# A change to a kernel

A Trainium2 kernel in Tile. Each change is traced through the code before it is run; then its result is given, and at the end why.

## The inputs

From the reference program:

~~~python
D_MODEL = 1024
BATCH = 1
SEQ = 1024
DEPTH = 1
N_META = 16
BLOCK = 128
META_PAD = BLOCK - N_META
RET_HEADS = 4
RET_DK = D_MODEL // 8
RET_DV = D_MODEL // 4
DIFF_HEADS = 8
DIFF_HD = D_MODEL // 16
DIFF_VD = 2 * DIFF_HD
CONV_WIDTH = D_MODEL
CONV_K = 3
N_BRANCH = 3
BRANCH_W = D_MODEL
D_FF = 4 * D_MODEL
EPS = 1e-6
NEG_INF = -1e30
IN_WIDTHS = (RET_HEADS * RET_DK, RET_HEADS * RET_DK, RET_HEADS * RET_DV, RET_HEADS * RET_DV,
             2 * DIFF_HEADS * DIFF_HD, 2 * DIFF_HEADS * DIFF_HD, DIFF_HEADS * DIFF_VD,
             CONV_WIDTH, CONV_WIDTH, CONV_WIDTH, N_BRANCH * D_MODEL)
D_IN = sum(IN_WIDTHS)
kernel_name = "hybrid_retention_diffattn_shortconv_block"
_drawn_inputs = setup_inputs
def setup_inputs(seed: int = 0) -> dict:
    key = jax.random.key(seed)
    ks = jax.random.split(key, 13)
    nrm = jax.random.normal
    f32 = jnp.float32
    return {
        "x": nrm(ks[0], (BATCH, SEQ, D_MODEL), f32),
        "meta_tokens": nrm(ks[1], (N_META, D_MODEL), f32),
        "norm1_w": 1.0 + 0.02 * nrm(ks[2], (DEPTH, D_MODEL), f32),
        "w_in": nrm(ks[3], (DEPTH, D_MODEL, D_IN), f32) * D_MODEL ** -0.5,
        "conv_w": nrm(ks[4], (DEPTH, CONV_K, CONV_WIDTH), f32) * CONV_K ** -0.5,
        "diff_lambda": 0.1 * nrm(ks[5], (DEPTH, 4, DIFF_HD), f32),
        "diff_subln_w": 1.0 + 0.02 * nrm(ks[6], (DEPTH, DIFF_VD), f32),
        "w_branch": nrm(ks[7], (DEPTH, N_BRANCH, BRANCH_W, D_MODEL), f32) * BRANCH_W ** -0.5,
        "w_out": nrm(ks[8], (DEPTH, D_MODEL, D_MODEL), f32) * D_MODEL ** -0.5,
        "norm2_w": 1.0 + 0.02 * nrm(ks[9], (DEPTH, D_MODEL), f32),
        "w_up": nrm(ks[10], (DEPTH, D_MODEL, D_FF), f32) * D_MODEL ** -0.5,
        "w_down": nrm(ks[11], (DEPTH, D_FF, D_MODEL), f32) * D_FF ** -0.5,
        "final_norm_w": 1.0 + 0.02 * nrm(ks[12], (D_MODEL,), f32),
    }
def setup_inputs(seed=0):
    import zlib
    import numpy as np
    out = dict(_drawn_inputs(seed))
    spreads = {}
    factors = {'diff_subln_w': 7.148, 'norm2_w': 3.545, 'final_norm_w': 2.875}
    for name, (base, spread) in spreads.items():
        noise = np.random.default_rng([zlib.crc32(name.encode()), seed]).standard_normal(out[name].shape)
        drawn = base * np.exp(spread * noise) if base else spread * noise
        out[name] = __import__('jax').numpy.asarray(drawn.astype(out[name].dtype))
    for name, factor in factors.items():
        out[name] = (out[name] * factor).astype(out[name].dtype)
    return out
~~~

## The kernel

This version passes the check below.

~~~python
import math
from contextlib import ExitStack, nullcontext
import numpy as np
import concourse.bacc as bacc
import concourse.bass as bass
import concourse.tile as tile
from concourse import mybir
from concourse._compat import with_exitstack
from concourse.bass_utils import run_bass_kernel_spmd
F32 = mybir.dt.float32
F32R = mybir.dt.float32r
I32 = mybir.dt.int32
AF = mybir.ActivationFunctionType
ALU = mybir.AluOpType
P = 128
D = 1024
SEQ = 1024
META = 16
T = SEQ + META
KT = D // P
FF = 4 * D
EPS = 1e-6
NEG = -1e30
LAM_INIT = 0.8 - 0.6 * math.exp(-0.3 * 0)
RH = 4
DH = 8
G_RQ, G_RK, G_RV, G_RG = 0, 4, 8, 16
G_DQ, G_DK, G_DV = 24, 32, 40
G_CB, G_CC, G_CX, G_GATE = 48, 56, 64, 72
CH_ALL = ((0, 348), (348, 346), (694, 346))
CH_TOK = ((META, 512), (META + 512, 512))
CH_CONV = ((META - 2, 342), (META + 340, 342), (META + 682, 342))
V_N1, V_N2, V_FN, V_CONV, V_SUB = 0, 8, 16, 24, 48
R_GK, R_KD, R_KM, R_S, R_S2 = 0, 4, 8, 12, 16
C_Z, C_ID, C_MASK, C_RT = 0, T, T + P, T + 2 * P
C_W = T + 2 * P + 20
SLOTS = {"H": 16, "A": 6, "Q": 4, "B": 4, "S": 2, "C": 8, "t2": 7, "R": 1}
PSB = {"mm": 3, "s": 2, "t": 2, "o": 1}
TCK = dict(schedule_with_timeline_sim=True)
TURNS = ("mm", "s", "t", "mm", "s", "t", "mm")
LOE = (0, 1)
SQP = (2,)
SQL = 0
VL = 2
HP = 0
LAG = 1
POOLF = ((1, 2, 3, 5, 6, 7), (1, 3, 5, 7), (1, 5))
TAIL = ((0, 512), (512, 256), (768, 256))
ATT_WAITS = (0, 0, 1, 1, 1, 2, 2, 2, 1, 1, 2, 2)
RET_WAITS = (2, 1, 2, 1, 2, 1, 2, 1, 2)
def split_cols(n):
    k = max(1, -(-n // 512))
    out, c = [], 0
    for i in range(k):
        w = -(-(n - c) // (k - i))
        w += w % 2
        w = min(w, n - c)
        out.append((c, w))
        c += w
    return out
@with_exitstack
def trunk_kernel(ctx: ExitStack, tc, x, w_in, w_branch, w_out, w_up, w_down, vecs, lam_in, consts, y):
    nc = tc.nc
    PSUM = bass.MemoryType.PSUM
    cp = ctx.enter_context(tc.tile_pool(name="cp", bufs=1))
    wp = ctx.enter_context(tc.tile_pool(name="wp", bufs=3))
    sp = ctx.enter_context(tc.tile_pool(name="sp", bufs=1))
    sm = ctx.enter_context(tc.tile_pool(name="sm", bufs=6))
    ps = ctx.enter_context(tc.tile_pool(name="ps", bufs=1, space=PSUM))
    dp = ctx.enter_context(tc.tile_pool(name="dp", bufs=1, space=bass.MemoryType.DRAM))
    uid = [0]
    def slot(tag, shape, dt=F32):
        uid[0] += 1
        return sp.tile(shape, dt, tag=tag, bufs=SLOTS[tag], name=f"{tag}{uid[0]}")
    def bank(tag):
        uid[0] += 1
        return ps.tile([P, 512], F32, tag=tag, bufs=PSB[tag], name=f"p{tag}{uid[0]}")
    def small(shape, tag, dt=F32, bufs=4):
        uid[0] += 1
        return sm.tile(shape, dt, tag=tag, bufs=bufs, name=f"{tag}{uid[0]}")
    def dram(shape):
        uid[0] += 1
        return dp.tile(shape, F32, tag=f"d{uid[0]}", name=f"d{uid[0]}")
    v = nc.vector
    a = nc.scalar
    def f32(ap):
        return ap.bitcast(F32)
    cst = cp.tile([P, C_W], F32, name="cst")
    vec = cp.tile([P, 49], F32, name="vec")
    onesr = cp.tile([P, P], F32R, name="onesr")
    epst = cp.tile([P, 1], F32, name="epst")
    wsub = cp.tile([P, 1], F32, name="wsub")
    nlam = cp.tile([P, 1], F32, name="nlam")
    ma = [cp.tile([96, 256], F32R, name=f"ma{i}") for i in range(1)]
    vm = [cp.tile([96, P], F32R, name=f"vm{i}") for i in range(2)]
    ident = cst[:, C_ID:C_ID + P]
    mask = cst[:, C_MASK:C_MASK + P]
    zb = cst[:, C_Z:C_Z + T]
    def rt(col, h, n=P):
        return cst[0:n, C_RT + col + h:C_RT + col + h + 1]
    with tc.high_priority():
        a.preload_act_table_set("natural_log_exp_and_others")
    v.memset(epst, EPS)
    ones = f32(onesr)
    v.memset(ones, 1.0)
    for t in ma + vm:
        v.memset(f32(t), 0.0)
    def split(src, hi, lo, eng=None):
        a.copy(out=hi, in_=src)
        (eng or v).tensor_tensor(out=lo, in0=src, in1=f32(hi), op=ALU.subtract)
    HW = D // 2
    def weights(src, tag=None, lo_eng=nc.gpsimd):
        out = []
        with tc.high_priority():
            for z in range(2):
                uid[0] += 1
                raw = wp.tile([P, HW], F32, tag="raw", name=f"raw{uid[0]}")
                nc.sync.dma_start(out=raw, in_=src[:, z * HW:(z + 1) * HW])
                if tag is None:
                    hi = wp.tile([P, HW], F32R, tag="whi", name=f"whi{uid[0]}")
                    lo = wp.tile([P, HW], F32R, tag="wlo", name=f"wlo{uid[0]}")
                else:
                    both = slot(tag, [P, 2, HW], F32R)
                    hi, lo = both[:, 0], both[:, 1]
                split(raw, hi, lo, lo_eng)
                out.append((hi, lo))
        return out
    def kstep(pt, wt, xs, i, c0, w, start, stop):
        hi, lo = wt[i // 4]
        s = slice((i % 4) * P, (i % 4 + 1) * P)
        xh, xl = xs[i]
        nc.tensor.matmul(pt, lhsT=hi[:, s], rhs=xh[:, c0:c0 + w], start=start, stop=False)
        nc.tensor.matmul(pt, lhsT=hi[:, s], rhs=xl[:, c0:c0 + w], start=False, stop=False)
        nc.tensor.matmul(pt, lhsT=lo[:, s], rhs=xh[:, c0:c0 + w], start=False, stop=stop)
    turns = ["mm"]
    spin = [0]
    def next_bank():
        spin[0] += 1
        return bank(turns[spin[0] % len(turns)])
    def gemm(wt, xs, c0, w):
        pt = next_bank()[:, 0:w]
        n = len(xs)
        for i in range(n):
            kstep(pt, wt, xs, i, c0, w, i == 0, i == n - 1)
        return pt
    def gemm2(wt, xs):
        pts = [next_bank() for _ in range(2)]
        n = len(xs)
        for i in range(n):
            for j in range(2):
                kstep(pts[j], wt, xs, i, j * 512, 512, i == 0, i == n - 1)
        return pts
    def rstd_from(ssq, n, r, u):
        a.activation(out=r, in_=ssq, func=AF.Ln, scale=1.0 / n, bias=epst)
        a.activation(out=r, in_=r, func=AF.Exp, scale=-0.5)
        v.scalar_tensor_tensor(out=u, in0=ssq, scalar=n * EPS, in1=r, op0=ALU.add, op1=ALU.mult)
        v.scalar_tensor_tensor(out=u, in0=u, scalar=-0.5 / n, in1=r, op0=ALU.mult, op1=ALU.mult)
        v.scalar_tensor_tensor(out=r, in0=u, scalar=1.5, in1=r, op0=ALU.add, op1=ALU.mult)
        return r
    def split_scaled(src, scale, hi, lo):
        a.activation(out=hi, in_=src, func=AF.Copy, scale=scale)
        v.scalar_tensor_tensor(out=lo, in0=src, scalar=scale, in1=f32(hi), op0=ALU.mult, op1=ALU.subtract)
    xr = [slot("C", [P, T]) for _ in range(KT)]
    def load_x(ks):
        with tc.high_priority():
            for k in ks:
                nc.sync.dma_start(out=xr[k], in_=x[:, k, :])
    H = [(slot("H", [P, T], F32R), slot("H", [P, T], F32R)) for _ in range(KT)]
    R = slot("R", [P, T])
    def first_groups(g0, g1):
        load_x(range(0, 1))
        with tc.high_priority():
            nc.sync.dma_start(out=vec, in_=vecs)
        wts = [weights(w_in[g0], lo_eng=nc.vector if LOE[0] else nc.gpsimd)]
        load_x(range(1, 3))
        wts.append(weights(w_in[g1], lo_eng=nc.vector if LOE[1] else nc.gpsimd))
        load_x(range(3, KT))
        pts = [[bank("mm") for _ in range(3)], [bank("s"), bank("s"), bank("t")]]
        def step(j, i):
            for (c0, w), pt in zip(CH_ALL, pts[j]):
                kstep(pt[:, 0:w], wts[j], H, i, c0, w, i == 0, i == KT - 1)
        def squares(k):
            a.activation(out=xr[k], in_=xr[k], func=AF.Square)
            if 0 < k < KT - 1:
                (nc.gpsimd if k in SQP else v).tensor_tensor(out=xr[0], in0=xr[0], in1=xr[k], op=ALU.add)
        for k in range(KT):
            split_scaled(xr[k], vec[:, V_N1 + k:V_N1 + k + 1], H[k][0], H[k][1])
            step(0, k)
            if k >= VL:
                step(1, k - VL)
            if k >= SQL:
                squares(k - SQL)
        for k in range(KT - SQL, KT):
            squares(k)
        for (c0, w), tag in zip(CH_ALL, ("o", "t", "o")):
            c = slice(c0, c0 + w)
            ssq = bank(tag)[:, 0:w]
            v.tensor_tensor(out=xr[0][:, c], in0=xr[0][:, c], in1=xr[KT - 1][:, c], op=ALU.add)
            nc.tensor.matmul(ssq, lhsT=ones, rhs=xr[0][:, c], start=True, stop=True)
            with tc.high_priority() if HP > 1 else nullcontext():
                rstd_from(ssq, D, R[:, c], slot("t2", [P, w]))
        for k in range(KT - VL, KT):
            step(1, k)
        return [[pt[:, 0:w] for (c0, w), pt in zip(CH_ALL, pp)] for pp in pts]
    def scaled(out, pt, c0, w):
        v.tensor_tensor(out=out, in0=pt, in1=R[:, c0:c0 + w], op=ALU.mult)
    def lambdas():
        lamt = slot("t2", [P, 320])
        nc.sync.dma_start(out=lamt[:, 0:256], in_=lam_in)
        lp = lamt[:, 256:320]
        ls = small([P, 4], "ls", bufs=1)
        for i in range(2):
            v.tensor_tensor(out=lp, in0=lamt[:, i * 128:i * 128 + 64], in1=lamt[:, i * 128 + 64:i * 128 + 128], op=ALU.mult)
            v.tensor_reduce(out=ls[:, i:i + 1], in_=lp, axis=mybir.AxisListType.X, op=ALU.add)
        a.activation(out=ls[:, 2:4], in_=ls[:, 0:2], func=AF.Exp)
        v.tensor_tensor(out=nlam, in0=ls[:, 3:4], in1=ls[:, 2:3], op=ALU.subtract)
        v.tensor_scalar(out=nlam, in0=nlam, scalar1=-LAM_INIT, scalar2=None, op0=ALU.add)
        v.tensor_scalar(out=wsub, in0=vec[:, V_SUB:V_SUB + 1], scalar1=1.0 - LAM_INIT, scalar2=None, op0=ALU.mult)
    dT = [dram([P, SEQ]) for _ in range(KT)]
    cT = [dram([P, SEQ]) for _ in range(KT)]
    rT = [dram([P, SEQ]) for _ in range(KT)]
    def meta_stack(dst, src, first, scale=None):
        n = src.shape[-1]
        hi_rows = (0, 64) if first else (0, 32)
        lo_row = 32 if first else 64
        for r0 in hi_rows:
            if scale is None:
                a.copy(out=dst[r0:r0 + META, 0:n], in_=src)
            else:
                a.activation(out=dst[r0:r0 + META, 0:n], in_=src, func=AF.Copy, scale=scale)
        if scale is None:
            v.tensor_tensor(out=dst[lo_row:lo_row + META, 0:n], in0=src, in1=f32(dst[0:META, 0:n]), op=ALU.subtract)
        else:
            v.scalar_tensor_tensor(out=dst[lo_row:lo_row + META, 0:n], in0=src, scalar=scale,
                                   in1=f32(dst[0:META, 0:n]), op0=ALU.mult, op1=ALU.subtract)
    def transpose_pairs(src, ncol, each):
        for half in range(2):
            tp = bank("t")
            for i in range(4):
                c0 = META + (half * 4 + i) * P
                nc.tensor.transpose(tp[:, i * P:(i + 1) * P], src[:, c0:c0 + P], ident)
            each(half, tp)
    def diff_dense(h, out):
        qs = 0.125 * 2.0 ** (h + 1)
        if h == 0:
            kp, vp = first_groups(G_DK, G_DV)
            nc.sync.dma_start(out=cst, in_=consts)
            lambdas()
        else:
            wt = weights(w_in[G_DK + h])
            kp = (gemm(wt, H, c0, w) for c0, w in CH_ALL)
        kh0 = slot("A", [P, T], F32R)
        kh1 = slot("A", [P, T], F32R)
        kl = slot("A", [P, T], F32R)
        for (c0, w), pt in zip(CH_ALL, kp):
            c = slice(c0, c0 + w)
            kt = slot("t2", [P, w])
            with tc.high_priority() if h == 0 and HP else nullcontext():
                scaled(kt, pt, c0, w)
            a.copy(out=kh0[0:64, c], in_=kt[0:64])
            a.copy(out=kh1[64:128, c], in_=kt[64:128])
            v.tensor_tensor(out=kl[0:64, c], in0=kt[0:64], in1=f32(kh0[0:64, c]), op=ALU.subtract)
            v.tensor_tensor(out=kl[64:128, c], in0=kt[64:128], in1=f32(kh1[64:128, c]), op=ALU.subtract)
            if c0 + w == T:
                nc.sync.dma_start(out=f32(kh0[64:128, :]), in_=f32(kh0[0:64, :]))
                nc.sync.dma_start(out=f32(kh1[0:64, :]), in_=f32(kh1[64:128, :]))
            yield
        if h > 0:
            wt = weights(w_in[G_DV + h])
            vp = (gemm(wt, H, c0, w) for c0, w in CH_ALL)
        vf = slot("B", [P, T])
        for (c0, w), pt in zip(CH_ALL, vp):
            scaled(vf[:, c0:c0 + w], pt, c0, w)
            yield
        wt = weights(w_in[G_DQ + h])
        q0 = slot("Q", [P, SEQ], F32R)
        q1 = slot("Q", [P, SEQ], F32R)
        vh = slot("C", [P, SEQ], F32R)
        vl = slot("C", [P, SEQ], F32R)
        for c0, w in CH_TOK:
            pt = gemm(wt, H, c0, w)
            c = slice(c0 - META, c0 - META + w)
            qt = slot("t2", [P, w])
            v.scalar_tensor_tensor(out=qt, in0=pt, scalar=qs, in1=R[:, c0:c0 + w], op0=ALU.mult, op1=ALU.mult)
            a.copy(out=q0[0:64, c], in_=qt[0:64])
            a.copy(out=q1[64:128, c], in_=qt[64:128])
            v.tensor_tensor(out=q0[64:128, c], in0=qt[0:64], in1=f32(q0[0:64, c]), op=ALU.subtract)
            v.tensor_tensor(out=q1[0:64, c], in0=qt[64:128], in1=f32(q1[64:128, c]), op=ALU.subtract)
            if c0 == META:
                tp = bank("t")
                nc.tensor.transpose(tp[0:META, 0:P], vf[:, 0:META], ident)
                meta_stack(vm[h % 2], tp[0:META, 0:P], False)
                transpose_pairs(vf, P, lambda i, tp: split(tp, vh[:, i * 512:i * 512 + 512], vl[:, i * 512:i * 512 + 512]))
            yield
        out.append(((q0, q1), (kh0, kh1), kl, vh, vl))
    def diff_attn(h, ops):
        q, kh, kl, vh, vl = ops
        slope = 2.0 ** -(h + 1)
        o32 = slot("C", [P, SEQ])
        def logits(b, m, st):
            n = META + P * b
            qc = slice((b - 1) * P, b * P)
            off = (8 - b) * P
            pt = slot("B" if m == 0 else "S", [P, n])
            rows = slice(64 * m, 64 * m + 64)
            mx = None
            for c0, w in split_cols(n):
                sps = bank("s")
                cw = max(w, 256)
                c = slice(c0, c0 + cw)
                nc.tensor.matmul(sps[:, 0:cw], lhsT=q[m][:, qc], rhs=kh[m][:, c], start=True, stop=False)
                nc.tensor.matmul(sps[:, 0:cw], lhsT=q[m][rows, qc], rhs=kl[rows, c], start=False, stop=True)
                mn = small([P, 1], "mx", bufs=8)
                v.tensor_tensor_reduce(out=pt[:, c0:c0 + w], in0=sps[:, 0:w], in1=zb[:, off + c0:off + c0 + w],
                                       scale=1.0, scalar=(-3.0e38 if mx is None else mx),
                                       op0=ALU.add, op1=ALU.max, accum_out=mn)
                mx = mn
            nb = small([P, 1], "nb")
            v.tensor_scalar(out=nb, in0=mx, scalar1=-slope, scalar2=None, op0=ALU.mult)
            a.activation(out=pt, in_=pt, func=AF.Exp, scale=slope, bias=nb, accum_out=st[:, m:m + 1])
            return pt
        def combine(p0, p1, st):
            rs = small([P, 2], "rs")
            v.reciprocal(out=rs, in_=st)
            v.tensor_scalar(out=p1, in0=p1, scalar1=rs[:, 1:2], scalar2=nlam, op0=ALU.mult, op1=ALU.mult)
            v.scalar_tensor_tensor(out=p0, in0=p0, scalar=rs[:, 0:1], in1=p1, op0=ALU.mult, op1=ALU.add)
        def values(g, att):
            op = bank("o")[:, 0:256]
            tp = bank("t")
            for i in range(2):
                nc.tensor.transpose(tp[0:META, i * P:(i + 1) * P], att[i][:, 0:META], ident)
            meta_stack(ma[0], tp[0:META, 0:256], True)
            nc.tensor.matmul(op, lhsT=vm[h % 2], rhs=ma[0], start=True, stop=False)
            for p in range(g + 1):
                tp = bank("t")
                ah = slot("t2", [P, 512], F32R)
                al = slot("t2", [P, 512], F32R)
                z = P if p == g else 0
                if z:
                    nc.gpsimd.memset(f32(ah[:, 0:P]), 0.0)
                    nc.gpsimd.memset(f32(al[:, 0:P]), 0.0)
                for tt in range(2):
                    for i in range(2):
                        if z and tt == 1 and i == 0:
                            continue
                        c0 = META + (2 * p + tt) * P
                        d0 = (1 - tt) * 256 + i * P
                        nc.tensor.transpose(tp[:, d0:d0 + P], att[i][:, c0:c0 + P], ident)
                split(tp[:, z:512], ah[:, z:512], al[:, z:512])
                for tt in range(2):
                    t = slice((2 * p + tt) * P, (2 * p + tt + 1) * P)
                    c = slice((1 - tt) * 256, (1 - tt) * 256 + 256)
                    last = p == g and tt == 1
                    nc.tensor.matmul(op, lhsT=vh[:, t], rhs=ah[:, c], start=False, stop=False)
                    nc.tensor.matmul(op, lhsT=vh[:, t], rhs=al[:, c], start=False, stop=False)
                    nc.tensor.matmul(op, lhsT=vl[:, t], rhs=ah[:, c], start=False, stop=last)
            a.copy(out=o32[:, g * 256:(g + 1) * 256], in_=op)
        def subnorm(g):
            oc = o32[:, g * 256:(g + 1) * 256]
            wk = slot("t2", [P, 2, 256])
            sq = slot("t2", [P, 2, 256], F32R)
            a.activation(out=wk[:, 0], in_=oc, func=AF.Square)
            split(wk[:, 0], sq[:, 0], sq[:, 1])
            ssq = bank("t")[:, 0:256]
            nc.tensor.matmul(ssq, lhsT=onesr, rhs=sq[:, 0], start=True, stop=False)
            nc.tensor.matmul(ssq, lhsT=onesr, rhs=sq[:, 1], start=False, stop=True)
            r = rstd_from(ssq, P, wk[:, 0], wk[:, 1])
            v.scalar_tensor_tensor(out=oc, in0=oc, scalar=wsub, in1=r, op0=ALU.mult, op1=ALU.mult)
        waits = ATT_WAITS
        att = []
        for b in range(1, 9):
            st = small([P, 2], "st")
            p0 = logits(b, 0, st)
            p1 = logits(b, 1, st)
            combine(p0, p1, st)
            att.append(p0)
            yield waits[b - 1]
            if b % 2 == 0:
                g = b // 2 - 1
                values(g, att[-2:])
                if g > 0:
                    subnorm(g - 1)
                yield waits[8 + g]
        subnorm(3)
        nc.gpsimd.dma_start(out=dT[h], in_=o32)
    def conv(f):
        u = slot("C", [P, SEQ + 2])
        wt = weights(w_in[G_CC + f])
        for c0, w in CH_CONV:
            pt = gemm(wt, H, c0, w)
            scaled(u[:, c0 - 14:c0 - 14 + w], pt, c0, w)
            yield
        wt = weights(w_in[G_CX + f])
        for c0, w in CH_CONV:
            pt = gemm(wt, H, c0, w)
            uc = u[:, c0 - 14:c0 - 14 + w]
            v.tensor_tensor(out=uc, in0=pt, in1=uc, op=ALU.mult)
            nc.gpsimd.tensor_tensor(out=uc, in0=uc, in1=R[:, c0:c0 + w], op=ALU.mult)
            yield
        yield from conv_out(f, u)
    def conv_out(f, u):
        wt = weights(w_in[G_CB + f])
        yt = slot("C", [P, SEQ])
        cw = [vec[:, V_CONV + 3 * f + i:V_CONV + 3 * f + i + 1] for i in range(3)]
        for c0, w in CH_TOK:
            pt = gemm(wt, H, c0, w)
            t0 = c0 - META
            yc = yt[:, t0:t0 + w]
            v.tensor_scalar(out=yc, in0=u[:, t0:t0 + w], scalar1=cw[0], scalar2=None, op0=ALU.mult)
            v.scalar_tensor_tensor(out=yc, in0=u[:, t0 + 1:t0 + 1 + w], scalar=cw[1], in1=yc, op0=ALU.mult, op1=ALU.add)
            v.scalar_tensor_tensor(out=yc, in0=u[:, t0 + 2:t0 + 2 + w], scalar=cw[2], in1=yc, op0=ALU.mult, op1=ALU.add)
            v.tensor_tensor(out=yc, in0=pt, in1=yc, op=ALU.mult)
            nc.gpsimd.tensor_tensor(out=yc, in0=yc, in1=R[:, c0:c0 + w], op=ALU.mult)
            if c0 != META:
                nc.gpsimd.dma_start(out=cT[f], in_=yt)
            yield
    def ret_dense(h, out):
        wt = weights(w_in[G_RK + h])
        k32 = slot("A", [P, T])
        for c0, w in CH_ALL:
            pt = gemm(wt, H, c0, w)
            scaled(k32[:, c0:c0 + w], pt, c0, w)
            yield
        wt = weights(w_in[G_RQ + h])
        q32 = slot("A", [P, SEQ])
        for c0, w in CH_TOK:
            pt = gemm(wt, H, c0, w)
            scaled(q32[:, c0 - META:c0 - META + w], pt, c0, w)
            yield
        vt = [[slot("C", [P, 4, 256], F32R) for _ in range(2)] for _ in range(2)]
        def turn(z, vf):
            tp = bank("t")
            nc.tensor.transpose(tp[0:META, 0:P], vf[:, 0:META], ident)
            mv = tp[0:META, 0:P]
            if h == 0 and z == 0:
                mv = slot("t2", [META, P])
                a.copy(out=mv, in_=tp[0:META, 0:P])
                late.append(lambda: meta_stack(ma[0][:, 0:P], mv, True))
            else:
                meta_stack(ma[0][:, z * P:(z + 1) * P], mv, True)
            def put_v(i, tp):
                split(tp.rearrange("p (c v) -> p c v", v=P), vt[i][0][:, :, z * P:(z + 1) * P], vt[i][1][:, :, z * P:(z + 1) * P])
            transpose_pairs(vf, P, put_v)
        prev = None
        for z in range(2):
            wt = weights(w_in[G_RV + 2 * h + z])
            vf = slot("B", [P, T])
            for c0, w in CH_ALL:
                pt = gemm(wt, H, c0, w)
                scaled(vf[:, c0:c0 + w], pt, c0, w)
                if prev is not None and c0 == 0:
                    turn(0, prev)
                yield
            prev = vf
        out.append((q32, k32, vt))
        late.append(lambda: turn(1, prev))
    def ret_gate(h, yt):
        for z in range(2):
            wt = weights(w_in[G_RG + 2 * h + z])
            for c0, w in CH_TOK:
                pt = gemm(wt, H, c0, w)
                yc = yt[z][:, c0 - META:c0 - META + w]
                gt = slot("t2", [P, w])
                sg = slot("t2", [P, w])
                scaled(gt, pt, c0, w)
                a.activation(out=sg, in_=gt, func=AF.Sigmoid)
                v.tensor_tensor(out=yc, in0=yc, in1=gt, op=ALU.mult)
                v.tensor_tensor(out=yc, in0=yc, in1=sg, op=ALU.mult)
                if c0 != META:
                    nc.gpsimd.dma_start(out=rT[2 * h + z], in_=yt[z])
                yield
    def mm3(out, l, r, start, stop):
        nc.tensor.matmul(out, lhsT=l[0], rhs=r[0], start=start, stop=False)
        nc.tensor.matmul(out, lhsT=l[0], rhs=r[1], start=False, stop=False)
        nc.tensor.matmul(out, lhsT=l[1], rhs=r[0], start=False, stop=stop)
    def ret_core(h, ops, yt):
        q32, k32, vt = ops
        qh = slot("Q", [P, SEQ], F32R)
        ql = slot("Q", [P, SEQ], F32R)
        kth = slot("Q", [P, SEQ], F32R)
        ktl = slot("Q", [P, SEQ], F32R)
        def put_k(i, tp):
            c = slice(i * 512, i * 512 + 512)
            a.activation(out=kth[:, c], in_=tp, func=AF.Copy, scale=rt(R_KD, h))
            v.scalar_tensor_tensor(out=ktl[:, c], in0=tp, scalar=rt(R_KD, h), in1=f32(kth[:, c]),
                                   op0=ALU.mult, op1=ALU.subtract)
        tp = bank("t")
        nc.tensor.transpose(tp[0:META, 0:P], k32[:, 0:META], ident)
        meta_stack(vm[h % 2], tp[0:META, 0:P], False, scale=rt(R_KM, h, META))
        transpose_pairs(k32, P, put_k)
        split(q32, qh, ql)
        sdec = math.exp(P * math.log1p(-2.0 ** (-5.0 - h)))
        pts = []
        for half in range(2):
            sps = bank("s")
            for i in range(4):
                c = half * 4 + i
                nc.tensor.matmul(sps[:, i * P:(i + 1) * P], lhsT=k32[:, META + c * P:META + (c + 1) * P],
                                 rhs=q32[:, c * P:(c + 1) * P], start=True, stop=True)
            ptf = slot("t2", [P, 4, P])
            v.scalar_tensor_tensor(out=ptf, in0=sps.rearrange("p (c i) -> p c i", i=P), scalar=rt(R_GK, h),
                                   in1=mask.unsqueeze(1).broadcast_to([P, 4, P]), op0=ALU.mult, op1=ALU.mult)
            ptr = slot("B", [P, 2, 4, P], F32R)
            split(ptf, ptr[:, 0], ptr[:, 1])
            pts.append(ptr)
        yield RET_WAITS[0]
        up = bank("s")[:, 0:256]
        nc.tensor.matmul(up, lhsT=vm[h % 2], rhs=ma[0], start=True, stop=True)
        st = slot("t2", [P, 256])
        a.copy(out=st, in_=up)
        sh = slot("S", [P, 2, 256], F32R)
        split(st, sh[:, 0], sh[:, 1])
        yt += [slot("A", [P, SEQ]) for _ in range(2)]
        def turn(c, ysb):
            tp = bank("t")
            for z in range(2):
                for j in range(2):
                    nc.tensor.transpose(tp[:, (2 * z + j) * P:(2 * z + j + 1) * P], ysb[:, j, z * P:(z + 1) * P], ident)
            for z in range(2):
                a.copy(out=yt[z][:, c * P:(c + 2) * P], in_=tp[:, z * 256:z * 256 + 256])
        pend = []
        for c in range(8):
            half, i = c // 4, c % 4
            cs = slice(c * P, (c + 1) * P)
            vc = (vt[half][0][:, i], vt[half][1][:, i])
            if c % 2 == 0:
                yp = bank("o")
            yo = yp[:, (c % 2) * 256:(c % 2) * 256 + 256]
            if c < 7:
                up = bank("s")[:, 0:256]
                mm3(up, (kth[:, cs], ktl[:, cs]), vc, True, True)
                nst = slot("t2", [P, 256])
                v.scalar_tensor_tensor(out=nst, in0=st, scalar=sdec, in1=up, op0=ALU.mult, op1=ALU.add)
                nsh = slot("S", [P, 2, 256], F32R)
                split(nst, nsh[:, 0], nsh[:, 1])
            mm3(yo, (pts[half][:, 0, i], pts[half][:, 1, i]), vc, True, False)
            mm3(yo, (qh[:, cs], ql[:, cs]), (sh[:, 0], sh[:, 1]), False, True)
            if c < 7:
                st, sh = nst, nsh
            if c % 2 == 1:
                bs = small([P, 2, 6], "bs")
                mv = small([P, 2, 2], "mv")
                ysb = slot("t2", [P, 2, 256])
                a.copy(out=ysb, in_=yp.rearrange("p (c v) -> p c v", v=256))
                for j in range(2):
                    v.bn_stats(out=bs[:, j], in_=ysb[:, j])
                    v.bn_aggr(out=mv[:, j], in_=bs[:, j])
                av = small([P, 2, 1], "av")
                v.tensor_scalar(out=av, in0=mv[:, :, 1:2], scalar1=rt(R_S2, h), scalar2=EPS, op0=ALU.mult, op1=ALU.add)
                it = small([P, 2, 1], "it", dt=I32)
                v.tensor_scalar(out=it, in0=av.bitcast(I32), scalar1=1, scalar2=None, op0=ALU.logical_shift_right)
                v.tensor_scalar(out=it, in0=it, scalar1=-1, scalar2=0x5f3759df, op0=ALU.mult, op1=ALU.add)
                rr = it.bitcast(F32)
                tt = small([P, 2, 1], "tt")
                for _ in range(4):
                    v.tensor_tensor(out=tt, in0=rr, in1=rr, op=ALU.mult)
                    v.scalar_tensor_tensor(out=tt, in0=tt, scalar=-0.5, in1=av, op0=ALU.mult, op1=ALU.mult)
                    v.scalar_tensor_tensor(out=rr, in0=tt, scalar=1.5, in1=rr, op0=ALU.add, op1=ALU.mult)
                v.tensor_scalar(out=rr, in0=rr, scalar1=rt(R_S, h), scalar2=None, op0=ALU.mult)
                for j in range(2):
                    v.tensor_scalar(out=ysb[:, j], in0=ysb[:, j], scalar1=mv[:, j, 0:1], scalar2=rr[:, j],
                                    op0=ALU.subtract, op1=ALU.mult)
                pend.append((c - 1, ysb))
            yield RET_WAITS[1 + c]
            if c % 2 == 0 and pend:
                turn(*pend.pop(0))
        turn(*pend.pop(0))
    def chain(*gens):
        for g in gens:
            yield from g
    def weave(core, fill):
        for n in core:
            for _ in range(n):
                next(fill, None)
        for _ in fill:
            pass
    late = []
    box = []
    for _ in diff_dense(0, box):
        pass
    for h in range(DH):
        ops = box.pop(0)
        nxt = diff_dense(h + 1, box) if h + 1 < DH else ret_dense(0, box)
        weave(diff_attn(h, ops), chain(nxt, conv(h)))
    prev = None
    for h in range(RH):
        for t in late:
            t()
        late.clear()
        ops = box.pop(0)
        yt = []
        fill = []
        if prev is not None:
            fill.append(ret_gate(h - 1, prev))
        if h + 1 < RH:
            fill.append(ret_dense(h + 1, box))
        weave(ret_core(h, ops, yt), chain(*fill))
        prev = yt
    for _ in ret_gate(RH - 1, prev):
        pass
    turns[:] = TURNS
    last_sig = [None]
    M = [None] * KT
    otags = ["Q"] * 4 + ["B"] * 4 + ["S"] * 2 + ["A"] * 6
    for br, src in ((2, cT), (1, dT), (0, rT)):
        def gate(f):
            if f >= KT:
                return None
            wt = weights(w_in[G_GATE + br * KT + f])
            out = []
            for c0, w in CH_TOK:
                pt = gemm(wt, H, c0, w)
                gt = slot("t2", [P, 512])
                scaled(gt, pt, c0, w)
                sig = a.activation(out=gt, in_=gt, func=AF.Sigmoid)
                last_sig[0] = sig
                out.append(gt)
            return out
        O = []
        def operands(ks):
            for k in ks:
                oh = slot(otags[2 * k], [P, SEQ], F32R)
                ol = slot(otags[2 * k + 1], [P, SEQ], F32R)
                nc.sync.dma_start(out=f32(ol), in_=src[k])
                for j in range(2):
                    c = slice(j * 512, (j + 1) * 512)
                    split(f32(ol[:, c]), oh[:, c], ol[:, c])
                O.append((oh, ol))
        gq = [gate(0)]
        operands(range(0, 4))
        gq.append(gate(1))
        operands(range(4, 8))
        for f in range(KT):
            gts = gq[f]
            wt = weights(w_branch[br * KT + f])
            if M[f] is None:
                M[f] = slot("C", [P, SEQ])
            if f == KT - 1:
                pts = gemm2(wt, O)
            else:
                pts = [gemm(wt, O, i * 512, 512) for i in range(2)]
            for i, pt in enumerate(pts):
                mc = M[f][:, i * 512:(i + 1) * 512]
                if br == 2:
                    v.tensor_tensor(out=mc, in0=pt, in1=gts[i], op=ALU.mult)
                else:
                    v.tensor_tensor(out=gts[i], in0=pt, in1=gts[i], op=ALU.mult)
                    v.tensor_tensor(out=mc, in0=mc, in1=gts[i], op=ALU.add)
            gq.append(gate(f + 2))
    with tc.issue_after(getattr(last_sig[0], "ins", last_sig[0])):
        a.preload_act_table_set("natural_log_exp_and_others")
    MO = []
    for k in range(KT):
        mh = slot("H", [P, SEQ], F32R)
        ml = slot("H", [P, SEQ], F32R)
        split(M[k], mh, ml)
        MO.append((mh, ml))
    X2, H2 = [], []
    acc = [None, None]
    for f in range(KT):
        wt = weights(w_out[f])
        x2 = slot("C", [P, SEQ])
        h2 = (slot(otags[2 * f], [P, SEQ], F32R), slot(otags[2 * f + 1], [P, SEQ], F32R))
        for i in range(2):
            uid[0] += 1
            c = slice(i * 512, (i + 1) * 512)
            raw = wp.tile([P, HW], F32, tag="raw", name=f"xr{uid[0]}")
            nc.sync.dma_start(out=raw, in_=x[:, f, META + i * 512:META + i * 512 + 512])
            pt = gemm(wt, MO, i * 512, 512)
            v.tensor_tensor(out=x2[:, c], in0=pt, in1=raw, op=ALU.add)
            split_scaled(x2[:, c], vec[:, V_N2 + f:V_N2 + f + 1], h2[0][:, c], h2[1][:, c])
        X2.append(x2)
        H2.append(h2)
    def sum_squares(c0, w):
        acc = slot("t2", [P, w])
        for k in range(KT):
            xc = X2[k][:, c0:c0 + w]
            if k == 0:
                a.activation(out=acc, in_=xc, func=AF.Square)
            else:
                sq = slot("t2", [P, w])
                a.activation(out=sq, in_=xc, func=AF.Square)
                v.tensor_tensor(out=acc, in0=acc, in1=sq, op=ALU.add)
        ssq = bank("o")[:, 0:w]
        nc.tensor.matmul(ssq, lhsT=ones, rhs=acc, start=True, stop=True)
        return ssq
    R2 = slot("R", [P, SEQ])
    for i in range(2):
        ssq = sum_squares(i * 512, 512)
        rstd_from(ssq, D, R2[:, i * 512:(i + 1) * 512], slot("t2", [P, 512]))
    NG = FF // (4 * P)
    def mlp_up(g):
        us = []
        for j in range(4):
            wt = weights(w_up[4 * g + j])
            uh = slot("H", [P, SEQ], F32R)
            ul = slot("H", [P, SEQ], F32R)
            for i in range(2):
                c = slice(i * 512, (i + 1) * 512)
                pt = gemm(wt, H2, i * 512, 512)
                ut = slot("t2", [P, 512])
                v.scalar_tensor_tensor(out=ut, in0=pt, scalar=0.0, in1=R2[:, c], op0=ALU.max, op1=ALU.mult)
                a.activation(out=ut, in_=ut, func=AF.Square)
                split(ut, uh[:, c], ul[:, c])
            us.append((uh, ul))
        return us
    def down_acc(wt, us, f, c0, w):
        pt = gemm([wt], us, c0, w)
        xc = X2[f][:, c0:c0 + w]
        v.tensor_tensor(out=xc, in0=pt, in1=xc, op=ALU.add)
    def last_down(wts, us, c0, w):
        acc = None
        ssq = bank("o")[:, 0:w]
        for f in range(KT):
            down_acc(wts[f // 2][f % 2], us, f, c0, w)
            xc = X2[f][:, c0:c0 + w]
            sq = slot("t2", [P, w])
            a.activation(out=sq, in_=xc, func=AF.Square)
            if f == 0:
                acc = sq
            elif f < KT - 1:
                (nc.gpsimd if w == 512 else v).tensor_tensor(out=acc, in0=acc, in1=sq, op=ALU.add)
            a.activation(out=xc, in_=xc, func=AF.Copy, scale=vec[:, V_FN + f:V_FN + f + 1])
            yield
        nc.tensor.matmul(ssq, lhsT=ones, rhs=acc, start=True, stop=False)
        nc.tensor.matmul(ssq, lhsT=ones, rhs=sq, start=False, stop=True)
        r = rstd_from(ssq, D, slot("t2", [P, w]), slot("t2", [P, w]))
        n = 2
        for j in range(KT // n):
            ot = slot("B", [P, n, w])
            for k in range(n):
                eng = nc.gpsimd if (n * j + k) % 8 in POOLF[TAIL.index((c0, w))] else v
                eng.tensor_tensor(out=ot[:, k], in0=X2[n * j + k][:, c0:c0 + w], in1=r, op=ALU.mult)
            nc.sync.dma_start(out=y[:, n * j:n * j + n, c0:c0 + w], in_=ot)
            yield
    us = mlp_up(0)
    for g in range(NG):
        nus = mlp_up(g + 1) if g + 1 < NG else None
        if g + 1 < NG:
            for fp in range(4):
                wt = weights(w_down[4 * g + fp])
                for z in range(2):
                    for i in range(2):
                        down_acc(wt[z], us, 2 * fp + z, i * 512, 512)
        else:
            wts = [weights(w_down[4 * g + fp], tag="H") for fp in range(4)]
            pieces = [last_down(wts, us, c0, w) for c0, w in TAIL]
            for _ in range(KT):
                next(pieces[0])
            for done, cur in zip(pieces, pieces[1:]):
                for f in range(KT):
                    next(cur)
                    if f >= LAG:
                        next(done, None)
                for _ in done:
                    pass
            for _ in pieces[-1]:
                pass
        us = nus
def shape_consts():
    i = np.arange(P, dtype=np.float64)[:, None]
    j = np.arange(T, dtype=np.float64)[None, :]
    dist = META + 7 * P + i - j
    z = np.where(dist >= 0, -dist, NEG)
    ident = np.eye(P)
    mask = (np.arange(P)[None, :] >= np.arange(P)[:, None]).astype(np.float64)
    cols = np.zeros((P, 20))
    r = np.arange(P, dtype=np.float64)
    sc = float(P) ** -0.5
    for h in range(RH):
        lg = math.log1p(-2.0 ** (-5.0 - h))
        cols[:, R_GK + h] = np.exp(-lg * (r + 1)) * sc
        cols[:, R_KD + h] = np.exp(lg * (P - 1 - r)) * sc
        cols[:META, R_KM + h] = np.exp(lg * (META - 1 - r[:META])) * sc
        cols[:, R_S + h] = np.exp(lg * (r + 1))
        cols[:, R_S2 + h] = np.exp(2 * lg * (r + 1))
    return np.concatenate([z, ident, mask, cols], axis=1).astype(np.float32)
def tile_cols(w):
    k, n = w.shape
    return np.ascontiguousarray(w.reshape(k // P, P, n // P, P).transpose(2, 1, 0, 3)).reshape(n // P, P, k)
def kernel(x, meta_tokens, norm1_w, w_in, conv_w, diff_lambda, diff_subln_w, w_branch, w_out,
           norm2_w, w_up, w_down, final_norm_w):
    g = [np.asarray(t) for t in (x, meta_tokens, norm1_w, w_in, conv_w, diff_lambda, diff_subln_w, w_branch,
                                 w_out, norm2_w, w_up, w_down, final_norm_w)]
    x, meta_tokens, norm1_w, w_in, conv_w, diff_lambda, diff_subln_w, w_branch, w_out, norm2_w, w_up, w_down, final_norm_w = g
    xt = np.concatenate([meta_tokens, x[0]], axis=0).T
    col = lambda t: t.reshape(KT, P).T
    vecs = np.concatenate([col(norm1_w[0]), col(norm2_w[0]), col(final_norm_w),
                           conv_w[0].reshape(3, KT, P).transpose(2, 1, 0).reshape(P, 3 * KT),
                           diff_subln_w[0].reshape(P, 1)], axis=1)
    wd = w_down[0].reshape(FF // 512, 4, P, 4, 2, P).transpose(0, 3, 2, 4, 1, 5).reshape(32, P, D)
    arrays = {
        "xt": xt.reshape(KT, P, T).transpose(1, 0, 2),
        "w_in": tile_cols(w_in[0]),
        "w_branch": np.concatenate([tile_cols(w_branch[0, i]) for i in range(3)], axis=0),
        "w_out": tile_cols(w_out[0]),
        "w_up": tile_cols(w_up[0]),
        "w_down": wd,
        "vecs": vecs,
        "lam": np.broadcast_to(diff_lambda[0].reshape(1, 256), (P, 256)),
        "consts": shape_consts(),
    }
    arrays = {k: np.ascontiguousarray(t) for k, t in arrays.items()}
    nc = bacc.Bacc("TRN2", target_bir_lowering=False, num_devices=1)
    aps = [nc.dram_tensor(k, t.shape, F32, kind="ExternalInput").ap() for k, t in arrays.items()]
    out = nc.dram_tensor("y", (P, KT, SEQ), F32, kind="ExternalOutput").ap()
    with tile.TileContext(nc, **TCK) as tc:
        trunk_kernel(tc, *aps, out)
    r = run_bass_kernel_spmd(nc, [arrays], core_ids=[0])
    yt = r.results[0]["y"]
    return np.ascontiguousarray(yt.transpose(1, 0, 2).reshape(D, SEQ).T).reshape(1, SEQ, D)
~~~

## The check

Each version is built for the chip and then run in the instruction-level simulator with its race detector on. The run must end, and the outputs must be finite and agree with the reference within bounds. A version can fail by a data race, a semaphore race, a deadlock, NaN or inf, wrong values, a read of memory that it has not written, or a refusal by the build. The simulator fills memory that was never written with NaN and refuses most reads of bytes that still belong to an earlier tile. Tile gives a tile its slot at its first write; tiles of one tag take their slots in the order in which the code first writes them, while other ready work may be reordered; a deadlock over slots is found when the kernel is built.

## Change 1, to the kernel above

~~~diff
--- before.py
+++ after.py
@@ -34,7 +34,7 @@
 R_GK, R_KD, R_KM, R_S, R_S2 = 0, 4, 8, 12, 16
 C_Z, C_ID, C_MASK, C_RT = 0, T, T + P, T + 2 * P
 C_W = T + 2 * P + 20
-SLOTS = {"H": 16, "A": 6, "Q": 4, "B": 4, "S": 2, "C": 8, "t2": 7, "R": 1}
+SLOTS = {"H": 16, "A": 4, "qs0": 2, "qs1": 2, "Q": 4, "B": 4, "S": 2, "C": 8, "t2": 7, "R": 1}
 PSB = {"mm": 3, "s": 2, "t": 2, "o": 1}
 TCK = dict(schedule_with_timeline_sim=True)
 TURNS = ("mm", "s", "t", "mm", "s", "t", "mm")
@@ -249,21 +249,17 @@
         else:
             wt = weights(w_in[G_DK + h])
             kp = (gemm(wt, H, c0, w) for c0, w in CH_ALL)
-        kh0 = slot("A", [P, T], F32R)
-        kh1 = slot("A", [P, T], F32R)
-        kl = slot("A", [P, T], F32R)
+        kk0 = slot("A", [P, T], F32R)
+        kk1 = slot("A", [P, T], F32R)
         for (c0, w), pt in zip(CH_ALL, kp):
             c = slice(c0, c0 + w)
             kt = slot("t2", [P, w])
             with tc.high_priority() if h == 0 and HP else nullcontext():
                 scaled(kt, pt, c0, w)
-            a.copy(out=kh0[0:64, c], in_=kt[0:64])
-            a.copy(out=kh1[64:128, c], in_=kt[64:128])
-            v.tensor_tensor(out=kl[0:64, c], in0=kt[0:64], in1=f32(kh0[0:64, c]), op=ALU.subtract)
-            v.tensor_tensor(out=kl[64:128, c], in0=kt[64:128], in1=f32(kh1[64:128, c]), op=ALU.subtract)
-            if c0 + w == T:
-                nc.sync.dma_start(out=f32(kh0[64:128, :]), in_=f32(kh0[0:64, :]))
-                nc.sync.dma_start(out=f32(kh1[0:64, :]), in_=f32(kh1[64:128, :]))
+            a.copy(out=kk0[0:64, c], in_=kt[0:64])
+            a.copy(out=kk1[64:128, c], in_=kt[64:128])
+            v.tensor_tensor(out=kk0[64:128, c], in0=kt[0:64], in1=f32(kk0[0:64, c]), op=ALU.subtract)
+            v.tensor_tensor(out=kk1[0:64, c], in0=kt[64:128], in1=f32(kk1[64:128, c]), op=ALU.subtract)
             yield
         if h > 0:
             wt = weights(w_in[G_DV + h])
@@ -292,9 +288,10 @@
                 meta_stack(vm[h % 2], tp[0:META, 0:P], False)
                 transpose_pairs(vf, P, lambda i, tp: split(tp, vh[:, i * 512:i * 512 + 512], vl[:, i * 512:i * 512 + 512]))
             yield
-        out.append(((q0, q1), (kh0, kh1), kl, vh, vl))
+        out.append(((q0, q1), (kk0, kk1), vh, vl))
     def diff_attn(h, ops):
-        q, kh, kl, vh, vl = ops
+        q, kk, vh, vl = ops
+        qs = [None, None]
         slope = 2.0 ** -(h + 1)
         o32 = slot("C", [P, SEQ])
         def logits(b, m, st):
@@ -302,14 +299,19 @@
             qc = slice((b - 1) * P, b * P)
             off = (8 - b) * P
             pt = slot("B" if m == 0 else "S", [P, n])
-            rows = slice(64 * m, 64 * m + 64)
+            if b % 2 == 1:
+                qs[m] = slot(f"qs{m}", [P, 2 * P], F32R)
+                q2 = slice((b - 1) * P, (b + 1) * P)
+                a.copy(out=qs[m][0:64, :], in_=f32(q[m][64:128, q2]))
+                a.copy(out=qs[m][64:128, :], in_=f32(q[m][0:64, q2]))
+            qx = qs[m][:, (1 - b % 2) * P:(2 - b % 2) * P]
             mx = None
             for c0, w in split_cols(n):
                 sps = bank("s")
                 cw = max(w, 256)
                 c = slice(c0, c0 + cw)
-                nc.tensor.matmul(sps[:, 0:cw], lhsT=q[m][:, qc], rhs=kh[m][:, c], start=True, stop=False)
-                nc.tensor.matmul(sps[:, 0:cw], lhsT=q[m][rows, qc], rhs=kl[rows, c], start=False, stop=True)
+                nc.tensor.matmul(sps[:, 0:cw], lhsT=q[m][:, qc], rhs=kk[m][:, c], start=True, stop=False)
+                nc.tensor.matmul(sps[:, 0:cw], lhsT=qx, rhs=kk[m][:, c], start=False, stop=True)
                 mn = small([P, 1], "mx", bufs=8)
                 v.tensor_tensor_reduce(out=pt[:, c0:c0 + w], in0=sps[:, 0:w], in1=zb[:, off + c0:off + c0 + w],
                                        scale=1.0, scalar=(-3.0e38 if mx is None else mx),
~~~

### Trace

1. The diff, hunk by hunk.
- `SLOTS`: tag "A" goes from 6 to 4 slots; new tags "qs0" and "qs1" get 2 slots each.
- `diff_dense`: `kh0`, `kh1`, `kl` (three "A" tiles) become `kk0`, `kk1` (two). The low part goes into the other 64 rows of each, and the two SBUF-to-SBUF DMAs are gone.
- `out.append`: the tuple shrinks to four elements, and `diff_attn` unpacks four.
- `logits`: on odd `b` a swapped copy of two query blocks is made in `qs[m]`. The second matmul uses `qx` against all 128 rows of `kk[m]`.

2. Do the new products add up to the right logits? For m=0, `q0` holds high in rows 0-63 and low in 64-127, and `kk0` is laid out the same way. The first matmul gives qh·kh + ql·kl. `qs[0][0:64]` takes `q[0][64:128]` (low) and `qs[0][64:128]` takes `q[0][0:64]` (high), so the second gives ql·kh + qh·kl. The sum is the full product; the old form lacked only ql·kl. For m=1, `q1` has high in 64-127 and low in 0-63, and `kk1` matches (`a.copy(out=kk1[64:128, c]...)`, low in `kk1[0:64, c]`). The swapped copy again pairs high with low. Values agree.

3. Block indices. b=1: `q2` = 0:256, `qx` = columns (1-1)·128 = 0 to 128, which is block 0. b=2: no new copy, `qx` = 128:256, which is block 1, matching `qc` = 128:256. b=5: `q2` = 512:768, `qx` = 0:128, `qc` = 512:640. b=8: the tile made at b=7 covers 768:1024, `qx` is its second half, 896:1024, equal to `qc`. Every `qs[m]` is set before it is read, because b starts at 1. The list `qs` lives in `diff_attn`, apart from the scalar `qs` in `diff_dense`.

4. Are the new operands legal? The ScalarE copies read SBUF partitions 64-127 and write 0-63, and the reverse, 64 partitions starting on quadrant boundaries; one input each. `v.tensor_tensor(out=kk0[64:128, c], in0=kt[0:64], in1=f32(kk0[0:64, c]))` has both SBUF inputs in quadrant 0, and the `kk1` line has both starting at partition 64. The Trainium skill, in "VectorE: DVE Perf Modes", warns of two SBUF inputs that start in different quadrants; neither line does that. The matmul operands are both F32R over 128 partitions from 0, with widths of at least 256 and at most 512, hence one bank.

5. Is each byte of `kk0` and `kk1` written before the matmuls read it? CH_ALL covers 0:348, 348:694, 694:1040. Each chunk writes all four half-tiles. With `cw = max(w, 256)`, b=1 has n=144, so columns 0:256 are read, inside 1040. The removed DMAs filled only rows that the subtractions now write. Nothing else referred to `kh` or `kl`.

6. Slots of "qs0" and "qs1": each attention head writes four tiles of each tag. The tile from b=1 is last read at b=2, and the two slots alternate, so the third tile (b=5) waits only for the reads at b=2. No cycle. The space falls by 2·4160 = 8320 bytes and grows by 4·1024 = 4096, so the pool does not grow.

7. Tag "A" in the attention phase. Head h holds `kk0`, `kk1`; the weave writes those of head h+1 meanwhile: four live. Head h+2's are written only in the next weave, after head h's last read. At h=7 the fill is `ret_dense(0, box)`, which writes `k32` and `q32`: again 2 + 2 = 4. This fits.

8. Tag "A" in the retention phase. At h=0, `k32`, `q32` are read before the first yield of `ret_core`. The fill writes the next `k32`, `q32`, and `yt` takes two more at the first `turn`. The first pair's reads do not depend on those writes, so the slots come free. At h=1, `prev` (two) and the current pair (two) are live; the current pair is freed early. The next `k32` comes after `ret_gate` in `chain`, whose final DMAs release `prev`. No cycle is visible with four.

9. Who else uses tag "A"? `otags = ["Q"] * 4 + ["B"] * 4 + ["S"] * 2 + ["A"] * 6` is not in the diff. In the branch loop, `operands` does `oh = slot(otags[2 * k], ...)` and `ol = slot(otags[2 * k + 1], ...)`. Indices 0-3 are "Q" (4 slots), 4-7 "B" (4 slots), 8-9 "S" (2 slots), 10-15 "A". So k=5 takes A tiles 1 and 2, k=6 takes 3 and 4, k=7 takes 5 and 6. The tag now has four slots. Can the first A tiles be released before the fifth is written?

10. Follow br=2, the first trip. `operands(range(0, 4))` and `operands(range(4, 8))` are emitted before any branch gemm. Tile 5 (one of k=7's pair) is first written by `nc.sync.dma_start(out=f32(ol), in_=src[k])`, and tile 6 by the `split` copy into `oh`; whichever order, the fifth needs a slot freed by k=5. The readers of k=5's pair are the `kstep` calls with i=5 inside `gemm(wt, O, i * 512, 512)` for f = 0..6 and `gemm2(wt, O)` for f = 7. The last reader is at f=7.

11. Could those readers run first? Each gemm has `n = len(xs)` = 8 and runs i = 0..7 into one PSUM tile. The i=7 step reads `O[7]`, the very pair waiting for a slot. The f=7 gemm stands behind f=0's on TensorE and itself reads `O[7]`; even its own i=7 matmul at j=0, and the bank evacuations that let f=7 get its banks, need it. With "mm" at 3, "s" at 2 and "t" at 2 banks, no later group can free banks without its i=7 step. So: O[7] waits for the release of O[5], O[5]'s release waits for f=7's matmuls, and those wait for f=0's, which wait for O[7]. A closed cycle on every schedule, since a tag's tiles take slots in code order.

12. Same tag further on: `h2 = (slot(otags[2 * f]...), slot(otags[2 * f + 1]...))` also needs six live A tiles through all of `mlp_up`. The same shortage would recur there, after the first.

13. Weighing. The new arithmetic, the swapped copies, the operand placements and the attention and retention slot use all close. The shrink of "A" to four slots does not: six operand tiles under that tag must be live together in the branch phase. The forecast is a slot deadlock, expected to be found while the kernel is built, before any value is computed.

Verdict before the run: it deadlocks (chance of passing: 2 in 100).

### Result

The version deadlocked.

~~~text
DeadlockException: Deadlock detected!
Tile B2318_13343 (needed by I-13344, InstDMACopy from kernel.py::626) is waiting for a slot of tag 'B' of pool 'sp' (bufs=4); all of that tag's slots are held by B2213_12222, B2214_12223, B2215_12229, B2216_12230.
Tile S2328_13425 (needed by I-13426, InstDMACopy from kernel.py::626) is waiting for a slot of tag 'S' of pool 'sp' (bufs=2); all of that tag's slots are held by S2223_12304, S2224_12305.
Tile Q2314_13329 (needed by I-13330, InstDMACopy from kernel.py::626) is waiting for a slot of tag 'Q' of pool 'sp' (bufs=4); all of that tag's slots are held by Q2209_12208, Q2210_12209, Q2211_12215, Q2212_12216.
Tile A2230_12326 (needed by I-12327, InstDMACopy from kernel.py::626) is waiting for a slot of tag 'A' of pool 'sp' (bufs=4); all of that tag's slots are held by A2225_12311, A2226_12312, A2227_12318, A2228_12319.
Tile whi2248_12538 (needed by I-12540, InstTensorCopy from kernel.py::109) is waiting for a slot of tag 'whi' of pool 'wp' (bufs=3); all of that tag's slots are held by whi2232_12340, whi2243_12473, whi2247_12532.
Tile raw2258_12663 (needed by I-12664, InstDMACopy from kernel.py::118) is waiting for a slot of tag 'raw' of pool 'wp' (bufs=3); all of that tag's slots are held by raw2248_12536, raw2253_12598, raw2254_12604.
Tile pt2251_12570 (needed by I-12571, InstMatmult from kernel.py::132) is waiting for a slot of tag 't' of pool 'ps' (bufs=2); all of that tag's slots are held by pt2234_12345, pt2245_12478.
If the tiles on a line above must be live at the same time, raise bufs= for their tag or give some of them another tag.
  line 809, in kernel: with tile.TileContext(nc, **TCK) as tc:
~~~

## Trying a fix

Steps 9 to 11 found it: `A2230_12326` is `ol` of k=7, and `A2225`, `A2226`, `A2227`, `A2228` are the pairs of k=5 and 6. A repair must supply six A slots; housing `qs` there avoids 4096 extra bytes and covers step 12's `h2`.

~~~diff
--- before.py
+++ after.py
@@ -35,5 +35,5 @@
 C_Z, C_ID, C_MASK, C_RT = 0, T, T + P, T + 2 * P
 C_W = T + 2 * P + 20
-SLOTS = {"H": 16, "A": 4, "qs0": 2, "qs1": 2, "Q": 4, "B": 4, "S": 2, "C": 8, "t2": 7, "R": 1}
+SLOTS = {"H": 16, "A": 6, "Q": 4, "B": 4, "S": 2, "C": 8, "t2": 7, "R": 1}
 PSB = {"mm": 3, "s": 2, "t": 2, "o": 1}
 TCK = dict(schedule_with_timeline_sim=True)
@@ -301,5 +301,5 @@
             pt = slot("B" if m == 0 else "S", [P, n])
             if b % 2 == 1:
-                qs[m] = slot(f"qs{m}", [P, 2 * P], F32R)
+                qs[m] = slot("A", [P, 2 * P], F32R)
                 q2 = slice((b - 1) * P, (b + 1) * P)
                 a.copy(out=qs[m][0:64, :], in_=f32(q[m][64:128, q2]))
~~~

Six A slots hold the pairs of k=5, 6 and 7 together, and `h2` too. The new risk is attention: two `kk` tiles of this head, two of the next (or `k32` and `q32`) and two `qs` tiles make exactly six. At b=3 both earlier `qs` tiles have had their last reads at b=2, so no seventh is live. Space returns to that of the passing kernel. Passing is likely. Chance of passing: 91 in 100.

The patched version passed the check.

The run confirms that six "A" slots serve the attention, retention and branch phases and `h2`; it was not made on a chip. The patch cures the fault for the check. It gives up the change's net saving of 4224 bytes per partition and the separate `qs0` and `qs1` slots: while four `kk` tiles are live, the copy at b=3 waits for the reads at b=2. Six "A" slots were not the only repair, as the try has it: mending `otags` instead would need other space for two 4096-byte tiles.

## Why change 1 failed

The deciding rule comes from the check's text and the message: a tile takes its slot at its first write, tiles of one tag take slots in code order, and a tile waits while all slots of its tag are held. All eight operand pairs have to be live together. Before the change, six "A" slots matched the six "A" entries of `otags`, so no operand waited on another of the same trip.

On a chip. The build stops while the instructions are being ordered, so no program exists and nothing reaches a chip.

The trace in hindsight. The forecast was right. Steps 9 to 11 decided it, and they hold: the unchanged `otags` list, the last reader at f=7 and the cycle through `O[7]`. The result confirms step 10's writer, the operand DMA. The failing build did not get to step 12's shortage of `h2` tiles, and the patched version has six slots for them. The message's "A" line names only branch operands, so it shows no shortage in the phases that steps 7 and 8 closed. Step 4 is wrong on one detail: the two inputs of the `kk0` line start in quadrant 0 but cover 64 partitions, which are quadrants 0 and 1. The rule goes by the start quadrant, so its finding stands.

To carry over. When a change lowers the slot count of a shared tag, look for every other user of that tag, including tags picked through a list such as `otags`, and count how many of those tiles one consumer needs live together.
